# A change to a kernel

A Trainium2 kernel in raw Bass. Each change is traced through the code before it is run; then its result is given, and at the end why.

## The inputs

From the reference program:

~~~python
D_MODEL = 1024
BATCH = 1
SEQ = 512
DEPTH = 1
GRID_W = 64
CTX_LEN = 256
N_DIR = 2
N_MOD = 6
NORM_EPS = 1e-6
RWKV_HEAD = 64
RWKV_HEADS = 8
D_RWKV = RWKV_HEADS * RWKV_HEAD
LORA_W = 64
LORA_A = 64
LORA_G = 128
RWKV_COLS = 3 * D_RWKV + LORA_W + LORA_A + LORA_G
GN_EPS = 64e-5
MLSTM_HEADS = 4
MLSTM_DQK = 64
MLSTM_DV = 128
D_MLSTM_QK = MLSTM_HEADS * MLSTM_DQK
D_MLSTM = MLSTM_HEADS * MLSTM_DV
MLSTM_CHUNK = 64
IN_SIZES = (RWKV_COLS, 2 * D_MLSTM_QK, D_MLSTM, N_DIR * MLSTM_HEADS, N_DIR * MLSTM_HEADS, D_MLSTM, D_MODEL, D_MODEL)
IN_COLS = RWKV_COLS + 2 * D_MLSTM_QK + 2 * D_MLSTM + 2 * N_DIR * MLSTM_HEADS + 2 * D_MODEL
PEER_HEADS = 8
N_KEYS = 128
N_EXPERTS = N_KEYS * N_KEYS
PEER_TOPK = 16
PEER_QDIM = 256
KEY_DIM = PEER_QDIM // 2
PEER_BLOCK = 128
kernel_name = "hybrid_rwkv7_mlstm_peer_dit_layer"
~~~

The reference program's inputs, by name, type and shape:

~~~text
x: float32 [1, 512, 1024]
c: float32 [1, 1024]
ctx: float32 [1, 256, 1024]
c_ctx: float32 [1024]
ada_w: float32 [1, 1024, 6144]
ada_b: float32 [1, 6144]
norm1_g: float32 [1, 1024]
w_in: float32 [1, 1024, 5392]
rwkv_conv: float32 [1, 3, 1792]
rwkv_w0: float32 [1, 2, 512]
rwkv_w_up: float32 [1, 2, 64, 512]
rwkv_a0: float32 [1, 2, 512]
rwkv_a_up: float32 [1, 2, 64, 512]
rwkv_g_up: float32 [1, 128, 512]
rwkv_k_k: float32 [1, 512]
rwkv_k_a: float32 [1, 512]
rwkv_r_k: float32 [1, 512]
rwkv_ln_w: float32 [1, 512]
rwkv_ln_b: float32 [1, 512]
mlstm_conv: float32 [1, 3, 512]
mlstm_i_b: float32 [1, 2, 4]
mlstm_f_b: float32 [1, 2, 4]
mlstm_norm_g: float32 [1, 512]
w_branch_a: float32 [1, 512, 1024]
w_branch_b: float32 [1, 512, 1024]
w_out: float32 [1, 1024, 1024]
norm2_g: float32 [1, 1024]
peer_wq: float32 [1, 1024, 2048]
peer_keys: float32 [1, 8, 2, 128, 128]
peer_u: float32 [1, 16384, 1024]
peer_v: float32 [1, 16384, 1024]
final_g: float32 [1024]
~~~

## The kernel

This version passes the check below. Parts that the changes do not touch are left out, as marked.

~~~python
from contextlib import ExitStack
import numpy as np
import concourse.bass as bass
from concourse import mybir
F32 = mybir.dt.float32
F32R = mybir.dt.float32r
U32 = mybir.dt.uint32
ALU = mybir.AluOpType
ACT = mybir.ActivationFunctionType
AX = mybir.AxisListType
P = 128
D = 1024
KT = D // P
# ... lines 14 to 16 left out
N_MOD = 6
# ... lines 18 to 20 left out
RW_TILES = 14
# ... lines 22 to 25 left out
MH = 4
DQK, DV = 64, 128
MC = 128
GROWS = 36
QK_TILES = 4
PH, NK, TOPK = 8, 128, 16
class Count:
    def __init__(self, eng, sem):
        self.eng, self.sem, self.n = eng, sem, 0
    def __call__(self, ins):
        ins.then_inc(self.sem, 1)
        self.n += 1
        self.eng.wait_ge(self.sem, self.n)
class Steps:
    def __init__(self, sem, names):
        self.sem, self.names = sem, list(names)
    def start(self, eng):
        eng.sem_inc(self.sem, 1)
    def wait(self, eng, i, name):
        eng.wait_ge(self.sem, i * len(self.names) + (self.names.index(name) + 2))
    def wait_last(self, eng, i):
        eng.wait_ge(self.sem, i * len(self.names) + 1)
    def mark(self, ins):
        ins.then_inc(self.sem, 1)
def product(pe, out, wh, wl, xh, xl, first, last):
    pe.matmul(out, wh, xh, start=first, stop=False)
    pe.matmul(out, wl, xh, start=False, stop=False)
    return pe.matmul(out, wh, xl, start=False, stop=last)
class Buffers:
    def __init__(self):
        self.used = []
    def semaphore(self, nc, name):
        s = nc.alloc_semaphore(name)
        self.used.append(s)
        return s
    def clear_semaphores(self, nc):
        nc.clear_and_free_semaphores(self.used)
        self.used = []
        nc.all_engine_barrier()
def alloc(nc, ctx, side="left"):
    def sb(name, shape, dt=F32):
        return ctx.enter_context(nc.sbuf_tensor(name, shape, dt, side=side))
    return sb
MOD_W = 512
MOD_TILES = N_MOD * D // MOD_W
MOD_FIRST = 2 * D // MOD_W
PER = MOD_W // P
LAG = 3
# ... lines 74 to 80 stand in the diff
            return b.semaphore(nc, name)
        def psum(name, shape):
            return ctx.enter_context(nc.psum_tensor(name, shape, F32))
        cc = sb("cc", [P, KT, 2])
        th = sb("cc_th", [P, KT, 2])
        g1 = sb("g1", [P, KT])
        bias = sb("ada_bias", [P, N_MOD * KT])
        scale = sb("scale1", [P, 2, KT])
        raw = sb("mod_raw", [P, PER, 2])
        raw2 = sb("mod_raw2", [P, LATE])
        silu_x = sb("silu_x", [P, D])
        ring = sb("win_ring", [P, 2, KT, P])
        wh, wl = sb("win_hi", [P, 2, KT, P], F32R), sb("win_lo", [P, 2, KT, P], F32R)
        cw = sb("conv_r", [P, RW_TILES, 3])
        cq = sb("conv_q", [P, QK_TILES, 3])
        h, xx, xc = b.h, b.acc, b.fC[:, 0:KT, :]
        ada = (b.fX[:, 0:KT, :], h[:, :, 0:MOD_W])
        flat_q = b.qX[:].rearrange("p a t -> p (a t)")
        rs = flat_q[:, D:D + TX + TC]
        ada_rows = [b.fX[:, KT + 2 * r:KT + 2 * r + 2, :].rearrange("p a t -> p (a t)") for r in range(3)]
        ada_rows.append(flat_q[:, 0:D])
        silu_c = b.qC[:].rearrange("p a t -> p (a t)")
        junk = h[:, 0:D // TC, TX:]
        row = b.fC[0:2, KT:KT + 6, :].rearrange("p (n a) t -> p n (a t)", a=2)
        flat_v = b.vM[:].rearrange("p n h v -> p (n h v)")
        sq = flat_v[:, 0:4 * (TX + TC)].rearrange("p (s n t) -> p s n t", s=2, n=2)
        late = flat_v[:, 0:2 * D].rearrange("p (s d) -> p s d", s=2)
        ps_x = psum("ps_px", [P, 2, TX])
        ps_c = [psum(f"ps_pc{k}", [P, 512]) for k in range(2)]
        ps_row = [psum(f"ps_row{k}", [P, MOD_W]) for k in range(2)]
        ps_b = psum("ps_bc", [P, 2, 512])
        ps_mod = ps_c[1]
        small_in, x_in, h_out, const_in, conv_in = sem("fr_small"), sem("fr_x"), sem("fr_h_out"), sem("fr_const"), sem("fr_conv")
        ada_in = [sem(f"fr_ada{k}") for k in range(2)]
        row_in = [sem(f"fr_row{k}") for k in range(PER)]
        tanh_done, silu_done, bc_mm, bc_out = sem("fr_tanh"), sem("fr_silu"), sem("fr_bc_mm"), sem("fr_bc_out")
        sq_done, paired, sum_mm, root_done = sem("fr_sq"), sem("fr_paired"), sem("fr_sum"), sem("fr_root")
        ada_mm, row_out, turned_mm = sem("fr_ada_mm"), sem("fr_row_out"), sem("fr_turned")
        scaled, h_hi, h_lo, h_done = sem("fr_scaled"), sem("fr_h_hi"), sem("fr_h_lo"), sem("fr_h_done")
        dve = sem("fr_dve")
        ring_in = [sem(f"proj_in{k}") for k in range(2)]
        mm_done = [sem(f"proj_mm{k}") for k in range(2)]
        centre = [sem(f"proj_centre{k}") for k in range(2)]
        taps = [sem(f"proj_taps{k}") for k in range(2)]
        w_hi = [sem(f"proj_w_hi{k}") for k in range(2)]
        w_lo = [sem(f"proj_w_lo{k}") for k in range(2)]
        one, col_done = sem("proj_vec"), sem("proj_col")
        late_in = [sem(f"mod2_in{k}") for k in range(2)]
        late_done = sem("mod2_done")
# ... lines 130 to 136 stand in the diff
            sp.dma_start(b.ident[:], a["ident"]).then_inc(small_in, 16)
            sp.dma_start(g1[:], a["norm1_g"]).then_inc(small_in, 16)
            sp.dma_start(bias[:], a["ada_b"]).then_inc(small_in, 16)
            sp.dma_start(ada[0], a["ada_w"][ORDER[0]]).then_inc(ada_in[0], 16)
            sp.dma_start(xx[:], a["xT"]).then_inc(x_in, 16)
            sp.dma_start(xc, a["ctxT"]).then_inc(x_in, 16)
            sp.dma_start(ada[1], a["ada_w"][ORDER[1]]).then_inc(ada_in[1], 16)
            for k in range(2):
                sp.dma_start(ring[:, k], a["w_rw"][k]).then_inc(ring_in[k], 16)
            sp.wait_ge(ada_mm, 1)
            sp.dma_start(ada[0], a["ada_w"][ORDER[2]]).then_inc(ada_in[0], 16)
            for r in range(PER):
                sp.dma_start(ada_rows[r], a["ada_rows"][r]).then_inc(row_in[r], 16)
            sp.dma_start(cw[:], a["rwkv_conv"]).then_inc(conv_in, 16)
            sp.dma_start(cq[:], a["mlstm_conv"]).then_inc(conv_in, 16)
            sp.dma_start(b.masks[:], a["rwkv_masks"]).then_inc(const_in, 16)
            sp.dma_start(b.unit[:], a["unit"]).then_inc(const_in, 16)
            sp.dma_start(b.block_ones[:], a["block_ones"]).then_inc(const_in, 16)
            sp.dma_start(b.w_gates[:], a["w_gates"]).then_inc(const_in, 16)
            sp.dma_start(b.wa_up[:], a["wa_up"]).then_inc(const_in, 16)
            sp.dma_start(b.rw_vecs[:], a["rw_vecs"]).then_inc(const_in, 16)
            sp.dma_start(b.rwo_vecs[:], a["rwo_vecs"]).then_inc(const_in, 16)
            def late_row(n):
                if n >= 2:
                    sp.wait_ge(late_done, n - 1)
                sp.dma_start(late[:, n % 2], a["ada_rows"][PER + n]).then_inc(late_in[n % 2], 16)
            for k in range(2):
                sp.wait_ge(w_lo[k], 1)
                sp.dma_start(ring[:, k], a["w_rw"][2 + k]).then_inc(ring_in[k], 16)
            sp.wait_ge(root_done, 3)
            for n in range(2):
                late_row(n)
            for j in range(0, KT, 2):
                sp.wait_ge(h_done, j + 2)
                sp.dma_start(h_dram[:, j:j + 2], xx[:, j:j + 2]).then_inc(h_out, 16)
            for t in range(4, RW_TILES + QK_TILES):
                sp.wait_ge(w_lo[t % 2], t // 2)
                sp.dma_start(ring[:, t % 2], a["w_rw"][t]).then_inc(ring_in[t % 2], 16)
                for n in range(2 * t - 6, 2 * t - 4):
                    late_row(n)
            for n in range(2 * (RW_TILES + QK_TILES) - 6, LATE):
                late_row(n)
            sp.wait_ge(h_out, 16 * (KT // 2))
            sp.wait_ge(const_in, 112)
        @block.gpsimd
        def _(g):
            def rest(i, k):
                g.wait_ge(w_hi[k], i + 1)
                g.tensor_tensor(wl[:, k], ring[:, k], wh[:, k], ALU.subtract).then_inc(w_lo[k], 1)
            def column_order(j):
                g.wait_ge(h_done, j + 1)
                g.tensor_copy(h[:, j, 0:TX].rearrange("p (w r) -> p w r", r=ROWS),
                              xx[:, j].rearrange("p (r w) -> p w r", w=GRID_W)).then_inc(col_done, 1)
# ... lines 190 to 198 left out
        def _(act):
# ... lines 200 to 217 left out
            act.activation(rs[:, 0:TX], ps_x[:, 0], ACT.Ln, bias=b.eps[:, 0:1], scale=1.0 / D).then_inc(root_done, 1)
            act.activation(rs[:, TX:], ps_c[0][:, 0:TC], ACT.Ln, bias=b.eps[:, 0:1], scale=1.0 / D).then_inc(root_done, 1)
# ... lines 220 to 227 left out
            def high(j):
                act.wait_ge(scaled, 2 * j + 2)
                for s, (lo, hi) in enumerate(halves):
                    m = act.activation(b.hh[:, j, lo:hi], value(j)[s], ACT.Identity, bias=b.mod[:, j, s:s + 1])
                m.then_inc(h_hi, 1)
            def whole(j):
                act.wait_ge(h_lo, j + 1)
                for s in range(2):
                    m = act.activation(value(j)[s], value(j)[s], ACT.Identity, bias=b.mod[:, j, s:s + 1])
                m.then_inc(h_done, 1)
# ... lines 238 to 244 left out
            for k in range(2):
                act.sem_inc(taps[k], 1)
            with act.Fori(0, n_r) as i:
                for k in range(2):
                    act.wait_ge(mm_done[k], i + 1)
# ... lines 250 to 255 left out
            for i in range(n_q):
                for k in range(2):
                    act.wait_ge(mm_done[k], n_r + i + 1)
# ... lines 259 to 266 left out
        def _(pe):
# ... lines 268 to 292 left out
            for n, t in enumerate(ORDER):
                for q in range(PER):
                    o = 2 * (t * PER + q)
# ... lines 296 to 304 left out
            for j in range(KT + LAG):
                if j < KT:
                    pe.wait_ge(h_lo, j + 1)
                    mm = channel(0, j)
                    if j == KT - 1:
                        mm.then_inc(mm_done[0], 1)
# ... lines 311 to 314 left out
            mm.then_inc(mm_done[1], 1)
            with pe.Fori(1, n_r + n_q) as i:
                for k in range(2):
                    pe.wait_ge(w_lo[k], i + 1)
                    pe.wait_ge(taps[k], i + 1)
# ... lines 320 to 323 left out
                    mm.then_inc(mm_done[k], 1)
        @block.vector
        def _(v):
# ... lines 327 to 339 left out
            for r in range(PER):
# ... lines 341 to 345 left out
            lo, hi = R_TILE * PER, (R_TILE + 1) * PER
            v.tensor_tensor(b.mod[:, lo:hi, :], raw[:], bias[:, lo:hi].unsqueeze(2).to_broadcast([P, PER, 2]), ALU.add)
            v.wait_ge(turned_mm, 1)
            link(v.tensor_tensor(b.mod[:, 0:lo, :], ps_mod[:, 0:2 * lo].rearrange("p (g s) -> p g s", s=2),
                                 bias[:, 0:lo].unsqueeze(2).to_broadcast([P, lo, 2]), ALU.add))
            for s in range(2):
                m = v.scalar_tensor_tensor(out=scale[:, s], in0=b.mod[:, KT:2 * KT, s], scalar=1.0, in1=g1[:],
# ... lines 353 to 360 left out
            def low(j):
                v.wait_ge(h_hi, j + 1)
                for s, (lo, hi) in enumerate(halves):
                    m = v.scalar_tensor_tensor(out=b.hl[:, j, lo:hi], in0=h[:, j, TX:] if s else xx[:, j],
                                               scalar=b.mod[:, j, s:s + 1], in1=b.hh[:, j, lo:hi],
                                               op0=ALU.add, op1=ALU.subtract)
                m.then_inc(h_lo, 1)
            scale_by(0)
            for j in range(KT):
                if j + 1 < KT:
                    scale_by(j + 1)
                low(j)
            def late_rows(t):
                for n in range(2 * t, min(2 * t + 2, LATE)):
                    v.wait_ge(late_in[n % 2], (n // 2 + 1) * 16)
                    v.scalar_tensor_tensor(out=late[:, n % 2], in0=late[:, n % 2], scalar=1.0, in1=silu_x[:], op0=ALU.mult,
                                           op1=ALU.mult, accum_out=raw2[:, n:n + 1]).then_inc(late_done, 1)
            for i in range(n_r):
                for k in range(2):
                    v.wait_ge(centre[k], i * 2 + 2)
                    t = i * 2 + k
                    z = ps_x[:, k].rearrange("p (r w) -> p r w", w=GRID_W)
                    o = b.fX[:, t, :].rearrange("p (r w) -> p r w", w=GRID_W)
                    zc, oc = ps_c[k][:, 0:TC], b.fC[:, t, :]
                    v.scalar_tensor_tensor(out=o[:, :, 1:], in0=z[:, :, :-1], scalar=cw[:, t, 0:1],
                                           in1=o[:, :, 1:], op0=ALU.mult, op1=ALU.add)
                    v.scalar_tensor_tensor(out=oc[:, 1:], in0=zc[:, :-1], scalar=cw[:, t, 0:1],
                                           in1=oc[:, 1:], op0=ALU.mult, op1=ALU.add).then_inc(one, 1)
                    v.wait_ge(one, i * 2 + k + 1)
                    v.scalar_tensor_tensor(out=o[:, :, :-1], in0=z[:, :, 1:], scalar=cw[:, t, 2:3],
                                           in1=o[:, :, :-1], op0=ALU.mult, op1=ALU.add)
                    v.scalar_tensor_tensor(out=oc[:, :-1], in0=zc[:, 1:], scalar=cw[:, t, 2:3],
                                           in1=oc[:, :-1], op0=ALU.mult, op1=ALU.add).then_inc(taps[k], 1)
                    late_rows(t)
            for i in range(n_q):
                for k in range(2):
                    v.wait_ge(centre[k], 2 * (n_r + i) + 2)
                    t = 2 * i + k
                    z = ps_x[:, k].rearrange("p (r w) -> p r w", w=GRID_W)
                    o = b.qX[:, t, :].rearrange("p (w r) -> p r w", r=ROWS)
                    zc, oc = ps_c[k][:, 0:TC], b.qC[:, t, :]
                    v.scalar_tensor_tensor(out=o[:, 1:, :], in0=z[:, :-1, :], scalar=cq[:, t, 0:1],
                                           in1=o[:, 1:, :], op0=ALU.mult, op1=ALU.add)
                    v.scalar_tensor_tensor(out=oc[:, 1:], in0=zc[:, :-1], scalar=cq[:, t, 0:1],
                                           in1=oc[:, 1:], op0=ALU.mult, op1=ALU.add).then_inc(one, 1)
                    v.wait_ge(one, RW_TILES + t + 1)
                    v.scalar_tensor_tensor(out=o[:, :-1, :], in0=z[:, 1:, :], scalar=cq[:, t, 2:3],
                                           in1=o[:, :-1, :], op0=ALU.mult, op1=ALU.add)
                    v.scalar_tensor_tensor(out=oc[:, :-1], in0=zc[:, 1:], scalar=cq[:, t, 2:3],
# ... lines 410 to 416 stand in the diff
N_MASKS = 4 + len(LEVELS)
def rwkv_masks():
    r = np.arange(C)
    out = np.zeros((C, 2, N_MASKS, C), np.float32)
    for z in range(2):
        first = (lambda s, t: s < t) if z == 0 else (lambda s, t: s > t)
        s_t = first(r[:, None], r[None, :])
        t_s = s_t.T
        def off(size):
            same = (r[:, None] // (2 * size)) == (r[None, :] // (2 * size))
            return same & ((r[:, None] // size) != (r[None, :] // size))
        out[:, z, M_NEG1_ST] = -0.5 * (off(1) & s_t).astype(np.float32)
        out[:, z, M_STRICT] = s_t
        out[:, z, M_NEG_INCL] = -0.5 * (s_t | np.eye(C, dtype=bool)).astype(np.float32)
        out[:, z, M_INCL] = s_t | np.eye(C, dtype=bool)
        for n, size in enumerate(LEVELS):
            out[:, z, M_OFF + n] = 0.5 * (off(size) & t_s)
    return np.concatenate([out, out], 0)
def phase_rwkv_features(nc, a, b, f, T, tag):
    nch = T // C
    with ExitStack() as ctx:
        sb = alloc(nc, ctx)
        def sem(name):
            return b.semaphore(nc, name + tag)
        wa_up, vecs = b.wa_up, b.rw_vecs
        half = sb("rw_half" + tag, [P, 4, PAIRS])
        ka = sb("rw_ka" + tag, [P, 2, PAIRS])
        w65 = sb("w65" + tag, [P, PAIRS, nch, C + 1])
        first = sb("w65_first" + tag, [P, nch, C + 1])
        tmp = sb("rw_tmp" + tag, [P, PAIRS, T])
        th = sb("rw_th" + tag, [P, 2, T])
        ps = [ctx.enter_context(nc.psum_tensor(f"ps_rf{k}" + tag, [P, 512], F32)) for k in range(4)]
        ps_n = [ctx.enter_context(nc.psum_tensor(f"ps_rn{k}" + tag, [P, 512], F32)) for k in range(PAIRS)]
        tanh_wd, half_done, proj = sem("rwf_tanh"), sem("rwf_half"), sem("rwf_proj")
        th_done, dec_done, a_done = sem("rwf_th"), sem("rwf_decay"), sem("rwf_a")
        sq_in, sq_done, norm_mm, norm_max, norm_root = (sem("rwf_kk"), sem("rwf_sq"), sem("rwf_norm"),
                                                        sem("rwf_max"), sem("rwf_sqrt"))
        dve, scanned, slot_done, normed = sem("rwf_dve"), sem("rwf_scanned"), sem("rwf_slot"), sem("rwf_normed")
        line_pool, line_act = sem("rwf_line_pool"), sem("rwf_line_act")
        block = ctx.enter_context(nc.Block())
        units = [(z, c) for z in range(2) for c in range(PAIRS)]
        @block.scalar
        def _(act):
            act.activation(f[0:64, 12, :], f[0:64, 12, :], ACT.Tanh).then_inc(tanh_wd, 1)
            for c in range(PAIRS):
                act.wait_ge(sq_in, c + 1)
                act.activation(tmp[:, c, :], b.kk[:, c, 0:T], ACT.Square).then_inc(sq_done, 1)
            act.wait_ge(half_done, 1)
            for n, (z, c) in enumerate(units):
                act.wait_ge(proj, n + 1)
                act.activation(th[:, n % 2], ps[2 * (n % 2)][:, 0:T], ACT.Tanh, bias=half[:, z, c:c + 1],
                               scale=0.5).then_inc(th_done, 1)
                act.activation(b.qa[:, z, c, 0:T], ps[2 * (n % 2) + 1][:, 0:T], ACT.Tanh,
                               bias=half[:, 2 + z, c:c + 1], scale=0.5).then_inc(a_done, 1)
# ... lines 471 to 473 left out
                act.activation(w65[:, c, :, 1:] if z == 0 else w65[:, c, :, 0:C],
                               th[:, n % 2].rearrange("p (n t) -> p n t", t=C), ACT.Exp,
                               bias=b.eps[:, 2:3], scale=-HALF_DECAY).then_inc(dec_done, 1)
                if z == 1:
                    act.wait_ge(a_done, n + 1)
                    act.activation(b.ke[:, z, c, 0:T], b.qa[:, z, c, 0:T], ACT.Identity, bias=ka[:, 1, c:c + 1],
# ... lines 480 to 561 left out
def phase_rwkv_scan(nc, a, b, f, T, tag, need_out):
    nch = T // C
    with ExitStack() as ctx:
        sb = alloc(nc, ctx)
        def sem(name):
            return b.semaphore(nc, name + tag)
# ... lines 568 to 577 left out
        psw = [[ctx.enter_context(nc.psum_tensor(f"ps_rs{g}{k}" + tag, [P, 2, 512], F32)) for k in range(2)]
# ... lines 579 to 596 left out
        block = ctx.enter_context(nc.Block())
# ... lines 598 to 883 left out
def phase_rwkv_output(nc, a, b, h_dram, mg, block):
    f = b.fX
    with ExitStack() as ctx:
        sb = alloc(nc, ctx)
        def sem(name):
            return b.semaphore(nc, name)
# ... lines 890 to 894 left out
        ps = [ctx.enter_context(nc.psum_tensor(f"ps_ro{k}", [P, TX], F32)) for k in range(8)]
# ... lines 896 to 903 left out
        def _(sp):
            mg.load(sp, 0, 0)
            for k in range(2):
                sp.dma_start(mg.h[:, 4 * k:4 * k + 4], h_dram[:, 4 * k:4 * k + 4]).then_inc(h_in[k], 16)
# ... lines 908 to 921 left out
        def _(act):
# ... lines 923 to 931 left out
            for n, (z, c) in enumerate(units):
                act.wait_ge(var_mm, n + 1)
                act.activation(sq[:, z, c], ps[n][:], ACT.Ln, bias=b.eps[:, 1:2], scale=1.0 / C).then_inc(rooted, 1)
# ... lines 935 to 967 left out
                                 j == 0, j == KT - 1)
                mm.then_inc(mg.w_mm, 1)
            o_tile(0)
            pe.wait_ge(vec_in, 16)
            pe.wait_ge(gd_done, 1)
            pe.wait_ge(rooted, len(units))
            for c in range(PAIRS):
                mm = pe.matmul(ps[4 + c][:], g_up[:, c * P:(c + 1) * P], gd[:], start=True, stop=True)
            mm.then_inc(gate_mm, 1)
            for n in range(1, O_TILES):
                o_tile(n)
        @block.vector
        def _(v):
            link = Count(v, dve)
            for c in range(PAIRS):
                m = v.tensor_scalar(bonus[:, c], b.ke[:, 0, c], vecs[:, 0, c:c + 1], None, ALU.mult)
            m.then_inc(bonus_in, 1)
            for n, (z, c) in enumerate(units):
                v.wait_ge(mean_mm, n + 1)
                v.scalar_tensor_tensor(out=b.rwo[:, z, c], in0=ps[n % 4][:], scalar=-1.0 / C, in1=b.rwo[:, z, c],
                                       op0=ALU.mult, op1=ALU.add).then_inc(centred, 1)
            v.wait_ge(tanh_done, 1)
            v.tensor_scalar(gd[:], gd[:], 0.5, 0.5, ALU.mult, ALU.add).then_inc(gd_done, 1)
            v.wait_ge(gate_mm, 1)
            for c in range(PAIRS):
                m = v.tensor_tensor(bonus[:, c], ps[4 + c][:], f[:, 8 + c, :], ALU.mult)
            m.then_inc(evac, 1)
            link(v.tensor_scalar(vecs[:, 2, :], vecs[:, 2, :], 2.0, None, ALU.mult))
            for n, (z, c) in enumerate(units):
                v.wait_ge(inverse, n + 1)
                m = v.tensor_tensor(sq[:, z, c], sq[:, z, c], b.rwo[:, z, c], ALU.mult)
            link(m)
            link(v.tensor_tensor(b.ya[:], sq[:, 0], sq[:, 1], ALU.add))
            for c in range(PAIRS):
                m = v.tensor_scalar(b.ya[:, c], b.ya[:, c], vecs[:, 1, c:c + 1], vecs[:, 2, c:c + 1], ALU.mult, ALU.add)
            link(m)
            v.wait_ge(evac, 1)
            link(v.tensor_tensor(b.ya[:], b.ya[:], bonus[:], ALU.add))
            v.wait_ge(gate_mm, 2)
            for c in range(PAIRS):
                m = v.tensor_tensor(b.ya[:, c], ps[4 + c][:], b.ya[:, c], ALU.mult)
            m.then_inc(mg.ya_done, 1)
            v.wait_ge(mg.ya_done, 1)
NEG_M, INTER, FLOOR = 0, 1, 2
COL_C, COL_W, COL_INTER, COL_FLOOR = 0, 1, 2, 3
F_ROW = 64
LN_MAX = 85.0
# ... lines 1015 to 1021 stand in the diff
        sb = alloc(nc, ctx)
        def sem(name):
            return b.semaphore(nc, name)
        wv, wg = b.win_v, b.w_gates
        th = sb("qk_tanh", [P, QK_TILES, TX])
        sg = sb("gate_scan", [GROWS, 2, T])
        bias = sb("gate_bias", [GROWS, 2])
        resets = sb("gate_resets", [GROWS, 2, NCH, MC])
        bsum = sb("gate_b", [GROWS, T])
        m = sb("gate_m", [GROWS, T])
        mp = sb("gate_mprev", [GROWS, NCH])
        c2 = sb("gate_c2", [GROWS, T])
# ... lines 1034 to 1055 stand in the diff
            sp.dma_start(b.select[:], a["select"]).then_inc(next_in, 16)
            sp.dma_start(b.m_mask[:], a["m_mask"]).then_inc(next_in, 16)
            sp.dma_start(b.mlstm_g[:], a["mlstm_g"]).then_inc(next_in, 16)
# ... lines 1059 to 1064 stand in the diff
                mm = pe.matmul(ps_c[0:F_ROW + GROWS, 0:TC], wg[:, j, :], b.h[:, j, TX:],
                               start=(j == 0), stop=(j == KT - 1))
            mm.then_inc(g_mm, 1)
            pe.wait_ge(v_in, 16)
            for n, t in enumerate(order):
                if n >= 2:
                    pe.wait_ge(v_out, n - 1)
                for j in range(KT):
                    mm = pe.matmul(ps_v[n % 2][:], b.h[:, j, t * MC:(t + 1) * MC], wv[:, j, :], start=(j == 0), stop=(j == KT - 1))
                mm.then_inc(v_mm, 1)
            pe.wait_ge(rows_done, 1)
            for n in range(NCH):
                for k in range(4):
                    o = (n * 2 + k % 2) * GROWS
                    tr = pe.transpose(ps_t[k // 2][:, o:o + GROWS], turn[:, k, n * MC:(n + 1) * MC], ident[:])
# ... lines 1080 to 1085 stand in the diff
            act.wait_ge(want[0], 1)
            act.activation(bsum[:], f, ACT.Abs).then_inc(act_done, 1)
            act.wait_ge(act_done, 1)
            act.activation(bsum[:], bsum[:], ACT.Exp, scale=-1.0).then_inc(act_done, 1)
            act.wait_ge(act_done, 2)
            act.activation(bsum[:], bsum[:], ACT.Ln, bias=1.0).then_inc(act_done, 1)
            act.wait_ge(ones_col, 1)
            def evict(n):
                act.wait_ge(v_mm, n + 1)
                act.activation(b.vM[:, order[n], :, 0:DV], ps_v[n % 2][:].rearrange("p (h v) -> p h v", v=DV),
                               ACT.Copy).then_inc(v_out, 1)
            for n in range(2):
                evict(n)
            act.wait_ge(want[1], 1)
            act.activation(rows[:, 4], rows[:, 4], ACT.Exp).then_inc(act_done, 1)
            act.activation(rows[:, INTER], rows[:, INTER], ACT.Exp).then_inc(act_done, 1)
            act.activation(rows[:, FLOOR], rows[:, FLOOR], ACT.Exp, scale=-1.0).then_inc(act_done, 1)
            for n in range(2, len(order)):
# ... lines 1104 to 1109 stand in the diff
            for s, (z, n) in enumerate(((b.qX, TX), (b.qC, TC))):
                v.wait_ge(tanh_done, s + 1)
                zf, tf = z[:], th[:, :, 0:n]
                link(v.scalar_tensor_tensor(out=zf, in0=tf, scalar=1.0, in1=zf, op0=ALU.add, op1=ALU.mult))
                link(v.tensor_scalar(z[:, 0:half], z[:, 0:half], 0.5, None, ALU.mult))
                link(v.tensor_scalar(z[:, half:], z[:, half:], 0.5 * DQK ** -0.5, None, ALU.mult))
            v.wait_ge(small_in, 48)
            v.wait_ge(g_mm, 1)
            for k, name in ((1, want[0]), (0, dve)):
                for lo, hi, rev in ((0, 32, False), (32, GROWS, True)):
                    for dst, src in (((0, TC), ps_c[:, 0:TC]), ((TC, T), ps_x[:])):
                        s = src[F_ROW * k + lo:F_ROW * k + hi, :]
                        m_ = v.tensor_scalar(sg[lo:hi, k, dst[0]:dst[1]], s[:, ::-1] if rev else s,
                                             bias[lo:hi, k:k + 1], None, ALU.add)
                if k:
                    m_.then_inc(want[0], 1)
                else:
                    link(m_)
            v.wait_ge(act_done, 3)
            link(v.scalar_tensor_tensor(out=f, in0=f, scalar=0.0, in1=bsum[:], op0=ALU.min, op1=ALU.subtract))
            link(v.tensor_tensor_scan(out=m[:], data0=f, data1=ig, initial=0.0, op0=ALU.add, op1=ALU.max))
            link(v.tensor_tensor_scan(out=bsum[:], data0=resets[:, 0].rearrange("p n t -> p (n t)"), data1=f,
                                      initial=0.0, op0=ALU.mult, op1=ALU.add))
            link(v.tensor_tensor(rows[:, 3], ig, bsum[:], ALU.subtract))
            link(v.memset(mp[:, 0:1], 0.0))
            link(v.tensor_copy(mp[:, 1:], m[:, MC - 1:T - 1:MC]))
            link(v.tensor_copy(c2[:], rows[:, 3]))
            link(v.tensor_tensor(c2[:, 0:T:MC], c2[:, 0:T:MC], mp[:], ALU.max))
            link(v.tensor_tensor_scan(out=rows[:, NEG_M], data0=resets[:, 1].rearrange("p n t -> p (n t)"),
                                      data1=c2[:], initial=0.0, op0=ALU.add, op1=ALU.max))
            big = [GROWS, NCH, MC]
            def chunks(ap):
                return ap.rearrange("p (n t) -> p n t", t=MC)
            link(v.tensor_tensor(chunks(rows[:, INTER]), mp[:].unsqueeze(2).to_broadcast(big),
                                 chunks(rows[:, NEG_M]), ALU.subtract))
            link(v.tensor_tensor(chunks(rows[:, 4]), chunks(rows[:, 3]),
                                 chunks(rows[:, NEG_M])[:, :, MC - 1:MC].to_broadcast(big), ALU.subtract))
            link(v.tensor_scalar(rows[:, FLOOR], m[:], -LN_MAX, None, ALU.max))
            v.tensor_scalar(rows[:, NEG_M], rows[:, NEG_M], -1.0, None, ALU.mult).then_inc(want[1], 1)
            v.wait_ge(want[1], 1)
            def in_time(dst, src, lo, hi):
                if lo == 0:
                    return v.tensor_copy(dst[lo:hi, :], src[lo:hi, :])
                v.tensor_copy(dst[lo:hi, 0:TC], src[lo:hi, 0:TC][:, ::-1]).then_inc(row_copy, 1)
                return v.tensor_copy(dst[lo:hi, TC:T], src[lo:hi, TC:T][:, ::-1])
            for k, kind, ready in ((COL_C, 3, 3), (COL_W, 4, 4), (COL_INTER, INTER, 5), (COL_FLOOR, FLOOR, 6)):
                v.wait_ge(act_done, ready)
                for lo, hi in ((0, 32), (32, GROWS)):
# ... lines 1158 to 1163 left out
            for k in range(2):
                v.tensor_copy(b.g_cols[:, k].rearrange("p n k r -> p (n k r)"),
                              ps_t[k][:, 0:NCH * 2 * GROWS]).then_inc(cols_done, 1)
def phase_mlstm(nc, a, b):
# ... lines 1168 to 1175 left out
    with ExitStack() as ctx:
        sb = alloc(nc, ctx)
        def sem(name):
            return b.semaphore(nc, name)
# ... lines 1180 to 1195 left out
        ps_s = [ctx.enter_context(nc.psum_tensor(f"ps_ms{k}", [P, 512], F32)) for k in range(2)]
        ps_e = [ctx.enter_context(nc.psum_tensor(f"ps_me{k}", [P, 512], F32)) for k in range(2)]
        ps_u = [ctx.enter_context(nc.psum_tensor(f"ps_mu{k}", [P, 512], F32)) for k in range(2)]
        ps_i = [ctx.enter_context(nc.psum_tensor(f"ps_mi{k}", [P, 512], F32)) for k in range(2)]
# ... lines 1200 to 1208 left out
        block = ctx.enter_context(nc.Block())
# ... lines 1210 to 1338 left out
        def _(act):
            def exponents(h):
                for z in range(2):
                    n = 2 * h + z
                    act.wait_ge(e_mm, n + 1)
                    for i in range(n_x):
                        t = slice(i * MC, (i + 1) * MC)
                        act.activation(pw[:, z, h, t], ps_e[(n + 1) % 2][:, t], ACT.Exp,
                                       bias=cols(COL_C, n_c + i, z, slice(h, h + 1))).then_inc(exp_done, 1)
# ... lines 1348 to 1379 left out
            act.activation(ssq[:], ssq[:], ACT.Ln, bias=b.eps[:, 0:1], scale=1.0 / DV).then_inc(rooted, 1)
# ... lines 1381 to 1487 left out
def phase_merge(nc, a, b, mg, first, block):
    with ExitStack() as ctx:
        sb = alloc(nc, ctx)
        def sem(name):
            return b.semaphore(nc, name)
# ... lines 1493 to 1500 left out
        ps = [ctx.enter_context(nc.psum_tensor(f"ps_mg{k}", [P, TX], F32)) for k in range(8)]
# ... lines 1502 to 1590 left out
        def _(act):
# ... lines 1592 to 1618 left out
            act.activation(rs[:], ps[1][:], ACT.Ln, bias=b.eps[:, 0:1], scale=1.0 / D).then_inc(rooted, 1)
            act.wait_ge(rooted, 1)
            act.activation(rs[:], rs[:], ACT.Exp, scale=-0.5).then_inc(rooted, 1)
            for j in range(KT):
                act.wait_ge(scaled, j + 1)
                act.activation(b.h2h[:, j], h2[:, j], ACT.Identity, bias=b.mod[:, 3 * KT + j, 0:1]).then_inc(h2_hi, 1)
# ... lines 1625 to 1628 left out
        def _(v):
# ... lines 1630 to 1643 left out
            link(v.tensor_scalar(gt[:], b.mod[:, 2 * KT:3 * KT, 0], 0.5, None, ALU.mult))
# ... lines 1645 to 1671 left out
            link(v.scalar_tensor_tensor(out=g2[:], in0=b.mod[:, 4 * KT:5 * KT, 0], scalar=1.0, in1=g2[:],
                                        op0=ALU.add, op1=ALU.mult))
            v.wait_ge(rooted, 2)
            def low(j):
                v.wait_ge(h2_hi, j + 1)
                v.scalar_tensor_tensor(out=b.h2l[:, j], in0=h2[:, j], scalar=b.mod[:, 3 * KT + j, 0:1], in1=b.h2h[:, j],
# ... lines 1678 to 1686 left out
class Hidden:
    AHEAD = 4
    def __init__(self, nc, ctx, a, b, a_dram):
# ... lines 1690 to 1694 left out
        self.ps = [ctx.enter_context(nc.psum_tensor(f"ps_a{k}", [P, TX], F32)) for k in range(2)]
# ... lines 1696 to 1699 left out
    def load(self, sp, t, q, first=False):
# ... lines 1701 to 1727 left out
def phase_route(nc, a, b, hidden, first, block):
    with ExitStack() as ctx:
        sb = alloc(nc, ctx)
        def sem(name):
            return b.semaphore(nc, name)
# ... lines 1733 to 1735 left out
        S = b.acc[:, 4:8].rearrange("p (h k) (t n) -> p h k t n", h=2, n=NK)
# ... lines 1737 to 1753 left out
        ps_q = [ctx.enter_context(nc.psum_tensor(f"ps_q{k}", [P, TX], F32)) for k in range(2)]
        ps_s = [ctx.enter_context(nc.psum_tensor(f"ps_sc{k}", [P, TT, NK], F32)) for k in range(2)]
# ... lines 1756 to 2037 left out
def phase_weights(nc, a, b, hidden, w_dram, block):
    SUB = 4
    S = 4
# ... lines 2041 to 2043 left out
    with ExitStack() as ctx:
        sb = alloc(nc, ctx)
        def sem(name):
            return b.semaphore(nc, name)
# ... lines 2048 to 2053 left out
        ps = [ctx.enter_context(nc.psum_tensor(f"ps_w{k}", [P, SUB, NK], F32)) for k in range(S)]
# ... lines 2055 to 2061 left out
        def bodies(eng, body, after=None):
# ... lines 2063 to 2137 left out
        def _(act):
            def measure(t, s):
                act.activation(away[:, s], iota, ACT.Abs, bias=b.slots[:, 3, bass.ds(t, 1)]).then_inc(dist, 1)
            def build(t, s, turn_):
                act.wait_ge(dist, turn_ * S + (s + 1))
                act.activation(oi[:, s, SUB - 2], away[:, s], ACT.Relu, bias=b.slots[:, 2, bass.ds(t, 1)],
# ... lines 2144 to 2162 left out
def phase_experts(nc, a, b, hidden, w_dram, out, block):
# ... lines 2164 to 2166 left out
    with ExitStack() as ctx:
        sb = alloc(nc, ctx)
        def sem(name):
            return b.semaphore(nc, name)
# ... lines 2171 to 2178 left out
        ps_y = [ctx.enter_context(nc.psum_tensor(f"ps_y{k}", [P, TX], F32)) for k in range(KT - 2)] + hidden.ps
# ... lines 2180 to 2229 left out
        def _(act):
# ... lines 2231 to 2254 left out
            act.activation(rs[:], ps_y[0][:], ACT.Ln, bias=b.eps[:, 0:1], scale=1.0 / D).then_inc(rooted, 1)
# ... lines 2256 to 2269 left out
        def _(v):
# ... lines 2271 to 2281 left out
            for j in range(KT):
                v.wait_ge(y_done, j + 1)
                v.scalar_tensor_tensor(out=b.x1[:, j], in0=ps_y[j][:], scalar=b.mod[:, 5 * KT + j, 0:1],
# ... lines 2285 to 2321 left out
            pe.matmul(ps_y[0][:], b.ones[:], sq[:, 0], start=True, stop=False)
            pe.wait_ge(squared, KT)
            mm = pe.matmul(ps_y[0][:], b.ones[:], sq[:, KT - 1], start=False, stop=True)
            mm.then_inc(summed, 1)
def build_program(nc, a, out):
    with ExitStack() as ctx:
        sb = alloc(nc, ctx)
        b = Buffers()
        b.ones = sb("ones", [P, P])
        b.eps = sb("eps", [P, 4])
        b.ident = sb("ident", [P, P])
        b.mod = sb("mod", [P, N_MOD * KT, 2])
        b.silu_c = sb("silu_c", [P, KT, 2])
        b.acc = sb("mixed", [P, KT, TX])
        b.ya, b.yb = b.acc[:, 0:PAIRS], b.acc[:, PAIRS:]
        mixers = ExitStack()
        b.masks = alloc(nc, mixers)("rwkv_masks", [P, 2, N_MASKS, C])
        b.unit = alloc(nc, mixers)("unit", [P, C])
        b.block_ones = alloc(nc, mixers)("block_ones", [P, P])
        const = ctx.enter_context(nc.semaphore("const_done"))
        with nc.Block() as block:
            @block.gpsimd
            def _(g):
                g.memset(b.ones[:], 1.0).then_inc(const, 1)
                g.memset(b.eps[:, 0:1], NORM_EPS).then_inc(const, 1)
                g.memset(b.eps[:, 1:2], GN_EPS).then_inc(const, 1)
                g.memset(b.eps[:, 2:3], -HALF_DECAY).then_inc(const, 1)
                g.wait_ge(const, 4)
        h_dram = nc.dram_tensor("h_scratch", [P, KT, TX], F32, kind="Internal").ap()
        with mixers:
            sm = alloc(nc, mixers)
            b.fX = sm("fX", [P, RW_TILES, TX])
            spent = ExitStack()
            b.fC = alloc(nc, spent, "right")("fC", [P, RW_TILES, TC])
            b.wa_up = sm("wa_up", [P, 2, D_RWKV])
            b.rw_vecs = sm("rw_vecs", [P, 6, PAIRS])
            b.rwo_vecs = sm("rwo_vecs", [P, 3, PAIRS])
            with ExitStack() as ml:
                sl = alloc(nc, ml)
                b.qX = sl("qX", [P, QK_TILES, TX])
                b.qC = sl("qC", [P, QK_TILES, TC])
                b.vM = sl("vM", [P, (TX + TC) // MC, MH, DV + 1])
                b.ends = sl("gate_ends", [GROWS, (TX + TC) // MC])
                b.neg_m = sl("gate_neg_m", [GROWS, TX])
                b.g_cols = sl("g_cols", [P, 2, (TX + TC) // MC, 2, GROWS])
                with ExitStack() as norm:
                    b.h = alloc(nc, norm)("h_f32", [P, KT, TX + TC])
                    b.w_gates = alloc(nc, norm)("win_gates", [P, KT, F_ROW + GROWS])
# ... lines 2370 to 2382 stand in the diff
                sr, gone = alloc(nc, rw), alloc(nc, spent, "right")
                b.ke = sr("ke", [P, 2, PAIRS, TX])
                b.kk = gone("kk", [P, PAIRS, TX])
                b.qa = gone("qa", [P, 2, PAIRS, TX])
                b.G = gone("G", [P, 2, PAIRS, TX // C * (C + 1)])
                b.state = gone("rw_state", [P, 2, PAIRS, C])
                phase_rwkv_features(nc, a, b, b.fC, TC, "_c")
                phase_rwkv_scan(nc, a, b, b.fC, TC, "_c", False)
                phase_rwkv_features(nc, a, b, b.fX, TX, "_x")
                b.rwo = sr("rwo", [P, 2, PAIRS, TX])
                phase_rwkv_scan(nc, a, b, b.fX, TX, "_x", True)
                spent.close()
                b.clear_semaphores(nc)
                late = alloc(nc, ctx, "right")
                b.h2h = late("h2_hi", [P, KT, TX], F32R)
                b.h2l = late("h2_lo", [P, KT, TX], F32R)
                merging = ExitStack()
                mg = MergeWeights(nc, merging, a, b)
                merge_block = ExitStack()
                block = merge_block.enter_context(nc.Block())
                phase_rwkv_output(nc, a, b, h_dram, mg, block)
        w_dram = nc.dram_tensor("w_scratch", [W_BLOCKS, P, NK, W_TOKENS], F32, kind="Internal").ap()
        a_dram = nc.dram_tensor("a_scratch", [NK, P, TX], F32, kind="Internal").ap()
        b.x1 = sb("x1", [P, KT, TX])
        first = FirstQuery(nc, ctx, b)
        with merging:
            with merge_block:
                phase_merge(nc, a, b, mg, first, block)
        hidden = Hidden(nc, ctx, a, b, a_dram)
        with ExitStack() as route:
            st = alloc(nc, route)
            b.slots = st("slots", [P, 5, TX + 16])
            joined = ExitStack()
            block = joined.enter_context(nc.Block())
            phase_route(nc, a, b, hidden, first, block)
            phase_weights(nc, a, b, hidden, w_dram, block)
        with joined:
            phase_experts(nc, a, b, hidden, w_dram, out, block)
def column(v):
    return v.reshape(-1, P).T
def weight_tiles(w):
    k, n = w.shape
    return w.reshape(k // P, P, n // P, P).transpose(2, 1, 0, 3)
def turned(x):
    return x.T.reshape(-1, P, x.shape[0]).transpose(1, 0, 2)
def laid_out(x, c, ctx, c_ctx, ada_w, ada_b, norm1_g, w_in, rwkv_conv, rwkv_w0, rwkv_w_up, rwkv_a0,
             rwkv_a_up, rwkv_g_up, rwkv_k_k, rwkv_k_a, rwkv_r_k, rwkv_ln_w, rwkv_ln_b, mlstm_conv,
             mlstm_i_b, mlstm_f_b, mlstm_norm_g, w_branch_a, w_branch_b, w_out, norm2_g, peer_wq,
             peer_keys, peer_u, peer_v, final_g):
    rw_cols = RW_TILES * P
# ... lines 2433 to 2436 left out
    for k, (w, bias) in enumerate(((w_i, mlstm_i_b[0]), (w_f, mlstm_f_b[0]))):
        for z in range(2):
            gates[:, F_ROW * k + 32 * z:F_ROW * k + 32 * z + MH] = w[:, z * MH:(z + 1) * MH]
            gate_bias[32 * z:32 * z + MH, k] = bias[z]
# ... lines 2441 to 2453 left out
    return {
        "xT": turned(x[0]), "ctxT": turned(ctx[0]),
        "cc": np.stack([c[0], c_ctx], -1).reshape(KT, P, 2).transpose(1, 0, 2),
        "ada_w": ada_w[0][:, :R_TILE * MOD_W].reshape(KT, P, R_TILE, MOD_W).transpose(2, 1, 0, 3), "ada_b": column(ada_b[0]),
        "ada_rows": ada_w[0][:, R_TILE * MOD_W:].T.reshape(PER + LATE, P, D), "norm1_g": column(norm1_g[0]),
# ... lines 2459 to 2461 left out
        "rwkv_conv": rwkv_conv[0].reshape(3, RW_TILES, P).transpose(2, 1, 0),
        "mlstm_conv": mlstm_conv[0].reshape(3, QK_TILES, P).transpose(2, 1, 0),
# ... lines 2464 to 2494 left out
~~~

## The check

Each version is built for the chip and then run in the instruction-level simulator with its race detector on. The run must end, and the outputs must be finite and agree with the reference within bounds. A version can fail by a data race, a semaphore race, a deadlock, NaN or inf, wrong values, a read of memory that it has not written, or a refusal by the build. The simulator fills memory that was never written with NaN and refuses most reads of bytes that still belong to an earlier tile.

## Change 1, to the kernel above

~~~diff
--- before.py
+++ after.py
@@ -74,7 +74,7 @@
 LATE = (MOD_TILES - MOD_FIRST) * PER
 ORDER = (0, 2, 1)
 R_TILE = 3
-def phase_front(nc, a, b, h_dram):
+def phase_front(nc, a, b, h_dram, block):
     with ExitStack() as ctx:
         sb = alloc(nc, ctx)
         def sem(name):
@@ -130,7 +130,8 @@
         n_r, n_q = RW_TILES // 2, QK_TILES // 2
         pairs = KT // 2
         halves = ((0, TX), (TX, TX + TC))
-        block = ctx.enter_context(nc.Block())
+        b.front_end = sem("fr_end")
+        b.front_mm, b.front_taps, b.front_h, b.front_col, b.front_const = mm_done, taps, h_done, col_done, const_in
         @block.sync
         def _(sp):
             sp.dma_start(cc[:], a["cc"]).then_inc(small_in, 16)
@@ -410,7 +411,7 @@
                                            in1=oc[:, :-1], op0=ALU.mult, op1=ALU.add).then_inc(taps[k], 1)
                     late_rows(RW_TILES + t)
             v.wait_ge(late_done, LATE)
-            v.tensor_tensor(b.mod[:, R_TILE * PER + PER:, 0], raw2[:], bias[:, R_TILE * PER + PER:], ALU.add).then_inc(dve, 1)
+            v.tensor_tensor(b.mod[:, R_TILE * PER + PER:, 0], raw2[:], bias[:, R_TILE * PER + PER:], ALU.add).then_inc(b.front_end, 1)
 HALF_DECAY = 0.5 * DECAY
 LEVELS = [2, 4, 8, 16, 32]
 M_NEG1_ST, M_STRICT, M_NEG_INCL, M_INCL, M_OFF = 0, 1, 2, 3, 4
@@ -1015,7 +1016,7 @@
 UNITS = 2 * MH
 V_ORDER = [(TX + n * MC) // MC for n in range(TC // MC)] + list(range(TX // MC))
 V_LATE = 2
-def phase_values(nc, a, b):
+def phase_values(nc, a, b, block):
     T = TX + TC
     NCH = T // MC
     with ExitStack() as ctx:
@@ -1034,22 +1035,25 @@
         rows = sb("gate_rows", [GROWS, 5, T])
         turn = sb("gate_turn", [GROWS, 4, T])
         ident = sb("gate_ident", [GROWS, GROWS])
+        ps_t = [ctx.enter_context(nc.psum_tensor(f"ps_gt{k}", [P, 512], F32)) for k in range(2)]
+        ps_v = [ctx.enter_context(nc.psum_tensor(f"ps_pv{k}", [P, 512], F32)) for k in range(2)]
         ps_x = ctx.enter_context(nc.psum_tensor("ps_gx", [P, TX], F32))
         ps_c = ctx.enter_context(nc.psum_tensor("ps_gc", [P, 512], F32))
-        ps_v = [ctx.enter_context(nc.psum_tensor(f"ps_pv{k}", [P, 512], F32)) for k in range(2)]
-        ps_t = [ctx.enter_context(nc.psum_tensor(f"ps_gt{k}", [P, 512], F32)) for k in range(2)]
         v_in, small_in, next_in = sem("val_in"), sem("mlg_in"), sem("mls_in")
         v_mm, v_out, g_mm = sem("val_mm"), sem("val_out"), sem("val_g_mm")
         tanh_done, dve, ones_col = sem("val_tanh"), sem("val_dve"), sem("ones_column")
         act_done, t_done, cols_done = sem("mlg_act"), sem("mlg_t"), sem("mlg_cols")
         want = [sem(f"mlg_want{k}") for k in range(2)]
         rows_done, row_copy = sem("mlg_rows"), sem("mlg_row_copy")
-        block = ctx.enter_context(nc.Block())
+        tiles = (RW_TILES + QK_TILES) // 2
         f, ig = sg[:, 1, :], sg[:, 0, :]
         order = V_ORDER[:len(V_ORDER) - V_LATE]
         @block.sync
         def _(sp):
+            for k in range(2):
+                sp.wait_ge(b.front_taps[k], tiles + 1)
             sp.dma_start(wv[:], a["w_mv"]).then_inc(v_in, 16)
+            sp.wait_ge(b.front_end, 1)
             sp.dma_start(bias[:], a["gate_bias"]).then_inc(small_in, 16)
             sp.dma_start(resets[:], a["gate_resets"]).then_inc(small_in, 16)
             sp.dma_start(ident[:], a["ident"][0:GROWS, 0:GROWS]).then_inc(small_in, 16)
@@ -1059,6 +1063,9 @@
             sp.wait_ge(next_in, 48)
         @block.tensor
         def _(pe):
+            pe.wait_ge(b.front_const, 112)
+            pe.wait_ge(b.front_h, KT)
+            pe.wait_ge(b.front_col, KT)
             for j in range(KT):
                 pe.matmul(ps_x[0:F_ROW + GROWS, :], wg[:, j, :], b.h[:, j, 0:TX], start=(j == 0), stop=(j == KT - 1))
             for j in range(KT):
@@ -1080,6 +1087,8 @@
             tr.then_inc(t_done, 1)
         @block.scalar
         def _(act):
+            for k in range(2):
+                act.wait_ge(b.front_taps[k], tiles + 1)
             act.activation(th[:], b.qX[:], ACT.Tanh, scale=0.5).then_inc(tanh_done, 1)
             act.wait_ge(dve, 3)
             act.activation(th[:, :, 0:TC], b.qC[:], ACT.Tanh, scale=0.5).then_inc(tanh_done, 1)
@@ -1104,6 +1113,7 @@
                 evict(n)
         @block.vector
         def _(v):
+            v.wait_ge(b.front_end, 1)
             v.memset(b.vM[:, :, :, DV:], 1.0).then_inc(ones_col, 1)
             link = Count(v, dve)
             half = QK_TILES // 2
@@ -2370,13 +2380,16 @@
                     with ExitStack() as parts:
                         sp_ = alloc(nc, parts)
                         b.hh, b.hl = sp_("h_hi", [P, KT, TX + TC], F32R), sp_("h_lo", [P, KT, TX + TC], F32R)
-                        phase_front(nc, a, b, h_dram)
+                        front_block = ExitStack()
+                        block = front_block.enter_context(nc.Block())
+                        phase_front(nc, a, b, h_dram, block)
                     later = alloc(nc, ml, "right")
                     b.select = later("select", [GROWS, UNITS, P])
                     b.m_mask = later("m_mask", [P, 2, MC])
                     b.mlstm_g = later("mlstm_g", [P, MH])
                     b.win_v = later("win_v", [P, KT, MH * DV])
-                    phase_values(nc, a, b)
+                    with front_block:
+                        phase_values(nc, a, b, block)
                     phase_mlstm(nc, a, b)
             b.clear_semaphores(nc)
             with ExitStack() as rw:
~~~

### Trace

1. The hunks, in order.
- `phase_front` takes `block`. Its own `nc.Block()` goes. It adds semaphore `fr_end` and exports `mm_done`, `taps`, `h_done`, `col_done` and `const_in`.
- The last vector instruction of the front increments `b.front_end` instead of `dve`.
- `phase_values` takes `block`, and its PSUM order becomes `ps_t`, `ps_v`, `ps_x`, `ps_c`. Its own block goes, and `tiles` is new.
- Its SP waits for both `front_taps` before `wv`, then for `front_end`. PE waits for `front_const`, `front_h` and `front_col`. ACT waits for both taps. Vector waits for `front_end`.
- `build_program` opens one block before the front and closes it after the values. The front's tensors and `hh`/`hl` are released in between, so bytes are reused with no barrier.

2. Wait values. `tiles = (14 + 4) // 2 = 9`. ACT gives each `taps[k]` one `sem_inc`. Vector adds 7 in the `n_r` loop (i = 0..6) and 2 in the `n_q` loop, so the final value is 1+9 = 10 = `tiles + 1`. At i=0 the value becomes 2, at i=4 it becomes 6, and at the last trip 10. Only the last trip meets the wait. `const_in` gets seven DMAs (masks, unit, block_ones, w_gates, wa_up, rw_vecs, rwo_vecs), 7*16 = 112. `h_done` and `col_done` get one each per j, so 8 = KT. `front_end` gets one. All are totals, so no partial set of increments can meet them.

3. Does the renamed increment strand a wait? `dve` in the front is fed through `Count`, which waits only for its own increments. The old final increment followed every printed `link`, and no printed line waits on it. The left-out vector lines precede it on the same queue, so a wait there could not have needed it without hanging before.

4. PSUM, in allocation order. Front: `ps_px` banks 0-1, `ps_pc` 2-3, `ps_row` 4-5, `ps_bc` 6-7. Values: `ps_t` 0-1, `ps_v` 2-3, `ps_gx` 4, `ps_gc` 5. The gate matmuls may start while Vector still taps banks 0-3, and they write only 4 and 5, the old `ps_row` banks. The final ACT use of `ps_row` is in left-out lines. The rows feed `turned_mm`, then `b.mod`, `scale`, `scaled`, and finally `h_done`, and PE waits for `h_done` at 8. `ps_v` is first written after `pe.wait_ge(v_in, 16)`. That DMA is issued only after both taps reach 10, so the last reads of `ps_c[k]` are over. `ps_t` waits for `rows_done`, later still. The Trainium skill's PSUM page makes simultaneous access to one bank and quadrant an error. No such pair appears here.

5. SBUF addresses, bytes per partition, left side.
- Persistent through acc: 512+16+512+384+64+16384 = 17872. Masks, unit and block_ones add 5376, giving 23248 (nine masks: `4 + len(LEVELS)`).
- `fX` 28672 gives 51920. `wa_up` and the vectors 4240 give 56160. `qX`, `qC`, `vM` 24672 give 80832.
- ends, neg_m, g_cols 5528 give 86360. `h` 24576 gives 110936. `w_gates` 3200 gives 114136.
- `hh` runs to 138712 and `hl` to 163288. The front's small tensors up to `raw2` take 576, to 163864. `silu_x` runs to 167960, `ring` to 176152, `wh` to 184344, `wl` to 192536, `cw`/`cq` to 192752.

6. Right side, with about 208 KiB usable, roughly: `fC` from 198656, `select` from 194560, `m_mask` from 193536, `mlstm_g` from 193520, `win_v` 177136-193520. So `win_v` covers `wh`, `wl`, `cw` and `cq`. Could it touch `silu_x` or `raw2`, which `late_rows(RW_TILES + t)` uses after the last tap? They end at 167960, below 177136. Even with the top as low as the front's own peak, 192752+14336 = 207088, `win_v` would start at 171232, still above. No overlap.

7. Are the readers of the covered bytes done when `wv` is issued? `wl` is written by Pool, and PE waits for `w_lo`. The PE chain ends in `mm_done`, ACT's centre follows `mm_done`, Vector waits for `centre`, and `taps` comes last. `cq[:, t, 2:3]` is read last by the very instruction that increments `taps[k]`. Earlier Vector reads are ahead of it in a strict FIFO queue. SP waits for k = 0 and 1, so both slots are covered.

8. Values' left tensors, from 114136: `th` to 122328, `sg` to 128472, bias and resets to 134624, bsum, m, mp, c2 to 143864, `rows` to 159224, `turn` to 171512, ident to 171656. ACT writes `th` after taps 10, while the front's tail may still run. `th` lies wholly in `hh`, whose readers are Vector's `low(j)` and the matmuls, all over by then. It misses `silu_x`, `raw2` and front `bias`.

9. `turn` covers front `bias`, `raw2`, `silu_x` and part of `ring`. Its writers run behind Vector's `v.wait_ge(b.front_end, 1)`, and that increment is on the last instruction reading `raw2` and `bias`. Front `silu_x` was read only by Vector, before it. The bias, resets and ident DMAs follow `sp.wait_ge(b.front_end, 1)`; the `ring` bytes under ident were consumed before the last matmul.

10. `vM` holds `late` during the front. The ones memset comes after `front_end`, which follows `v.wait_ge(late_done, LATE)`. All late DMAs were waited for through `late_in`. Evictions wait for `ones_col`.

11. Inputs of the first new instructions. The gate matmuls read `h[:, j, 0:TX]` (Pool, `col_done` 8), `h[:, j, TX:]` (ACT `whole`, `h_done` 8) and `w_gates` (`const_in` 112, a full count, as the DMA page of the Trainium skill requires). ACT's tanh reads all of `qX`. Both tap semaphores stand at 10, and the second `o` write precedes the incrementing instruction on Vector. `qC` is read only after `dve` 3.

12. Could the queues lock? SP finishes the front's loads before waiting for taps. Vector's late rows need only DMAs SP has already queued. PE's three new waits need ACT, Pool and SP work of the front, none of which needs values' PE. Vector needs `tanh_done`, ACT's first tanh needs only taps, and PE's `v_in` needs taps. No cycle.

13. Two phases sharing a block with the first phase's tensors released is also the form of `phase_rwkv_output` with `phase_merge`. Semaphore names are distinct, and they are cleared only after `phase_mlstm`. One semaphore is added. The total cannot be formed.

14. Weighing. The riskiest new access is the `wv` DMA over `wh`, `wl`, `cw` and `cq` while late rows still run. `sp.wait_ge(b.front_taps[k], tiles + 1)` closes it, together with the gap down to `silu_x`. What remains is the left-out uses of `ps_row` and the unseen semaphore total. The forecast is a pass.

Verdict before the run: it passes the check (chance of passing: 88 in 100).

### Result

The version passed the check. It also gave the right result on a Trainium2 chip.

## Why change 1 passed

A near version failed with a data race:

~~~text
RaceCondition: Single-core race (core 0)
WRITE(win_v) without proper synchronization with prior op READ(conv_q) which is Activation instruction #99, but this WRITE is only synchronized with Activation instructions through #97. The current op is SDMA packets on HWDGE queue of SP (qSPDynamicHW) engines 0,1,2,3,4,5,6,7,8,9,10,11,12,13,14,15 (#76 on engine 0).
Prior Instruction I-401 : ACT Activation out=[dt.float32@qC_set+512:[[1024, 128], [1, 256]]] in=[dt.float32@ps_pc0_set:[[512, 128], [1, 256]], 0, dt.float32@conv_q_set+7:[[12, 128], [1, 1]], 0] func=ActivationFunctionType.Copy  update:S[proj_centre0]++1
[cut]
~~~

From that version to this one:

~~~diff
--- before.py
+++ after.py
@@ -1052,5 +1052,5 @@
         def _(sp):
             for k in range(2):
-                sp.wait_ge(b.front_mm[k], tiles)
+                sp.wait_ge(b.front_taps[k], tiles + 1)
             sp.dma_start(wv[:], a["w_mv"]).then_inc(v_in, 16)
             sp.wait_ge(b.front_end, 1)
~~~

Sharing one block removes the barrier between the front and the values phase, so `win_v` can be loaded while front instructions still run. The printed sizes put `win_v` at roughly bytes 177136 to 193520 of a partition, across the front's `wh`, `wl`, `cw` and `cq`.

The near version waited for `b.front_mm[k]` at `tiles`, 9 per slot. That proves the last matmuls complete, but not the ACT and Vector work that follows them. ACT still has to form the centre tap from `cq`, and Vector the outer taps. The message names this pair: WRITE(win_v) against READ(conv_q), Activation instruction #99, I-401, which updates `proj_centre0`.

This version waits for `b.front_taps[k]` at `tiles + 1`. Each semaphore gets 1 from `act.sem_inc(taps[k], 1)`, then 7 and 2 from Vector, making 10. Vector's last reads of `cq` follow `v.wait_ge(centre[k], ...)`, so 10 on both slots covers ACT's read and Vector's. The bytes still needed later, `raw2` and the front's `bias`, lie below 177136. Their new users wait for `b.front_end`.

The deciding rule comes from the message and the code: with no barrier in between, a load over released bytes that compute engines used must wait for every engine's last use of them, read or write, not for an earlier stage of that pipeline. In the kernel before the change, the front's own block ended first.

The trace in hindsight. The forecast was right. Step 7 decided it by following `mm_done`, `centre` and `taps` to the last read of `cq`; the byte sums of steps 5, 6 and 8 recount correctly.

Step 6 is false in "uses after the last tap": `LATE` is 32, so `late_rows(17)` is range(34, 32), empty, and `late_rows(16)` is empty too. The last late rows, 30 and 31, come at tile 15. Step 14 repeats this in "while late rows still run"; only the final add of `raw2` and `bias` may remain.

Step 4 left the uses of `ps_row` in left-out lines, and step 13 left the semaphore total open. The pass settles both for this build, and the chip run gave the right result.

To carry over. When two phases are joined in one block and a load reuses the first phase's released bytes, find every engine that reads or writes those bytes and wait on the last stage of that pipeline; the matmul count does not cover the ACT and Vector reads of the tap weights.
